# Value projections computed feature-major and turned to token-major by PE transposes, in the mLSTM and dilated-attention mixers

A Trainium2 kernel in raw Bass, reviewed for correctness before it was run.

## The reference

~~~python
import math
import jax, jax.numpy as jnp
from jax import lax
import numpy as np
D_MODEL = 1024
BATCH = 1
SEQ = 512
DEPTH = 2
N_MIXERS = 2
N_SUB = 3
D_FF = 2816
MLSTM_HEADS = 8
MLSTM_DQK = D_MODEL // (2 * MLSTM_HEADS)
MLSTM_DV = D_MODEL // MLSTM_HEADS
MLSTM_CHUNK = 64
CONV_WIDTH = 4
MLSTM_QK_COLS = 2 * MLSTM_HEADS * MLSTM_DQK
MLSTM_V_COLS = MLSTM_HEADS * MLSTM_DV
MLSTM_PROJ = MLSTM_QK_COLS + 2 * MLSTM_V_COLS + 2 * MLSTM_HEADS
DIL_GROUPS = ((128, 1), (512, 4), (2048, 16))
N_GROUPS = len(DIL_GROUPS)
ATTN_HEADS = 8
ATTN_HEAD_DIM = D_MODEL // ATTN_HEADS
ATTN_PROJ = N_GROUPS * 3 * ATTN_HEADS * ATTN_HEAD_DIM
ALPHA = (2 * DEPTH) ** 0.25
BETA = (8 * DEPTH) ** -0.25
LN_EPS = 1e-5
RMS_EPS = 1e-6
N_MLSTM_LAYERS = (DEPTH + 1) // 2
N_ATTN_LAYERS = DEPTH // 2
kernel_name = 'hybrid_mlstm_dilated_attn_macaron_deepnorm_adaln'
def _layer_norm(x, g, b):
    xf = x.astype(jnp.float32)
    mu = xf.mean(-1, keepdims=True)
    var = jnp.square(xf - mu).mean(-1, keepdims=True)
    return ((xf - mu) * lax.rsqrt(var + LN_EPS) * g.astype(jnp.float32) + b.astype(jnp.float32)).astype(x.dtype)
def _swiglu(h, w_in, w_out):
    g, u = jnp.split(h @ w_in, 2, axis=-1)
    return (jax.nn.silu(g) * u) @ w_out
def _causal_dwconv(x, w):
    k_w, ch = w.shape
    xp = jnp.pad(x, ((0, 0), (k_w - 1, 0), (0, 0)))
    return lax.conv_general_dilated(xp, w[:, None, :].astype(x.dtype), window_strides=(1,), padding='VALID',
                                    dimension_numbers=('NWC', 'WIO', 'NWC'), feature_group_count=ch)
def _mlstm_cell_chunkwise(q, k, v, i_pre, log_f):
    B, S, H, DK = q.shape
    DV = v.shape[-1]
    L = MLSTM_CHUNK
    nc = S // L
    def chunks(t):
        return jnp.moveaxis(t.reshape((B, nc, L, H) + t.shape[3:]), 3, 1)
    qc = chunks(q.astype(jnp.float32)) * (DK ** -0.5)
    kc = chunks(k.astype(jnp.float32))
    vc = chunks(v.astype(jnp.float32))
    ig = chunks(i_pre)
    bcum = jnp.cumsum(chunks(log_f), axis=-1)
    b_last = bcum[..., -1]
    a = b_last[..., None] - bcum + ig
    m_loc = a.max(-1)
    wa = jnp.exp(a - m_loc[..., None])
    c_loc = jnp.einsum('bhcl,bhclv,bhclk->bhcvk', wa, vc, kc)
    n_loc = jnp.einsum('bhcl,bhclk->bhck', wa, kc)
    def step(carry, inp):
        c_st, n_st, m_st = carry
        cl, nl, ml, bl = inp
        m_new = jnp.maximum(bl + m_st, ml)
        sp = jnp.exp(bl + m_st - m_new)
        sl = jnp.exp(ml - m_new)
        c_new = sp[..., None, None] * c_st + sl[..., None, None] * cl
        n_new = sp[..., None] * n_st + sl[..., None] * nl
        return (c_new, n_new, m_new), (c_st, n_st, m_st)
    init = (jnp.zeros((B, H, DV, DK), jnp.float32), jnp.zeros((B, H, DK), jnp.float32),
            jnp.zeros((B, H), jnp.float32))
    xs = (jnp.moveaxis(c_loc, 2, 0), jnp.moveaxis(n_loc, 2, 0), jnp.moveaxis(m_loc, 2, 0), jnp.moveaxis(b_last, 2, 0))
    _, (c_prev, n_prev, m_prev) = lax.scan(step, init, xs)
    c_prev = jnp.moveaxis(c_prev, 0, 2)
    n_prev = jnp.moveaxis(n_prev, 0, 2)
    m_prev = jnp.moveaxis(m_prev, 0, 2)
    causal = jnp.tril(jnp.ones((L, L), dtype=bool))
    dlog = jnp.where(causal, bcum[..., :, None] - bcum[..., None, :] + ig[..., None, :], -jnp.inf)
    inter_log = bcum + m_prev[..., None]
    m = jnp.maximum(inter_log, dlog.max(-1))
    sc = jnp.einsum('bhcik,bhcjk->bhcij', qc, kc) * jnp.exp(dlog - m[..., None])
    inter_w = jnp.exp(inter_log - m)
    num = jnp.einsum('bhcij,bhcjv->bhciv', sc, vc) + inter_w[..., None] * jnp.einsum('bhcik,bhcvk->bhciv', qc, c_prev)
    den = sc.sum(-1) + inter_w * jnp.einsum('bhcik,bhck->bhci', qc, n_prev)
    h = num / jnp.maximum(jnp.abs(den), jnp.exp(-m))[..., None]
    return jnp.moveaxis(h, 1, 3).reshape(B, S, H, DV)
def _mlstm_mixer(h, w_in, gate_bias, conv_w, head_gain, w_out):
    B, S, _ = h.shape
    proj = h @ w_in
    qk = proj[..., :MLSTM_QK_COLS]
    v = proj[..., MLSTM_QK_COLS:MLSTM_QK_COLS + MLSTM_V_COLS]
    o = proj[..., MLSTM_QK_COLS + MLSTM_V_COLS:MLSTM_QK_COLS + 2 * MLSTM_V_COLS]
    gates = proj[..., MLSTM_QK_COLS + 2 * MLSTM_V_COLS:].astype(jnp.float32) + gate_bias.astype(jnp.float32)
    qk = jax.nn.silu(_causal_dwconv(qk, conv_w))
    q = qk[..., :MLSTM_QK_COLS // 2].reshape(B, S, MLSTM_HEADS, MLSTM_DQK)
    k = qk[..., MLSTM_QK_COLS // 2:].reshape(B, S, MLSTM_HEADS, MLSTM_DQK)
    v = v.reshape(B, S, MLSTM_HEADS, MLSTM_DV)
    i_pre = gates[..., :MLSTM_HEADS]
    log_f = jax.nn.log_sigmoid(gates[..., MLSTM_HEADS:])
    ht = _mlstm_cell_chunkwise(q, k, v, i_pre, log_f)
    ht = ht * lax.rsqrt(jnp.mean(jnp.square(ht), axis=-1, keepdims=True) + RMS_EPS)
    ht = ht.reshape(B, S, MLSTM_V_COLS) * head_gain.astype(jnp.float32)
    y = jax.nn.sigmoid(o.astype(jnp.float32)) * ht
    return y.astype(h.dtype) @ w_out
def _dilated_window_attention(q, k, v, window, dilation):
    B, S, H, Dh = q.shape
    blk = window // dilation
    unit = blk * dilation
    s_pad = -(-S // unit) * unit
    nb = s_pad // unit
    def to_blocks(t):
        t = jnp.pad(t.astype(jnp.float32), ((0, 0), (0, s_pad - S), (0, 0), (0, 0)))
        t = jnp.swapaxes(t.reshape(B, s_pad // dilation, dilation, H, Dh), 1, 2)
        return t.reshape(B, dilation, nb, blk, H, Dh)
    def with_prev(t):
        prev = jnp.pad(t, ((0, 0), (0, 0), (1, 0), (0, 0), (0, 0), (0, 0)))[:, :, :-1]
        return jnp.concatenate([prev, t], axis=3)
    qb = to_blocks(q)
    kc = with_prev(to_blocks(k))
    vc = with_prev(to_blocks(v))
    s = jnp.einsum('brnqhd,brnkhd->brnhqk', qb, kc) * (Dh ** -0.5)
    qi = jnp.arange(blk)[:, None]
    ki = jnp.arange(2 * blk)[None, :]
    band = (ki >= qi) & (ki <= qi + blk)
    has_prev = (jnp.arange(nb) > 0)[:, None, None] | (ki >= blk)[None]
    mask = band[None] & has_prev
    s = jnp.where(mask[:, None], s, -jnp.inf)
    mx = s.max(-1, keepdims=True)
    e = jnp.exp(s - mx)
    den = e.sum(-1)
    o = jnp.einsum('brnhqk,brnkhd->brnqhd', e, vc) / jnp.swapaxes(den, 3, 4)[..., None]
    lse = jnp.swapaxes(mx[..., 0] + jnp.log(den), 3, 4)
    def from_blocks(t):
        t = t.reshape((B, dilation, s_pad // dilation) + t.shape[4:])
        t = jnp.swapaxes(t, 1, 2).reshape((B, s_pad) + t.shape[3:])
        return t[:, :S]
    return from_blocks(o), from_blocks(lse)
def _dilated_mixer(h, w_in, w_out):
    B, S, _ = h.shape
    proj = (h @ w_in).reshape(B, S, N_GROUPS, 3, ATTN_HEADS, ATTN_HEAD_DIM)
    outs, lses = [], []
    for g, (window, dilation) in enumerate(DIL_GROUPS):
        o_g, lse_g = _dilated_window_attention(proj[:, :, g, 0], proj[:, :, g, 1], proj[:, :, g, 2], window, dilation)
        outs.append(o_g)
        lses.append(lse_g)
    wts = jax.nn.softmax(jnp.stack(lses, 0), axis=0)
    o = jnp.sum(wts[..., None] * jnp.stack(outs, 0), axis=0)
    return o.reshape(B, S, ATTN_HEADS * ATTN_HEAD_DIM).astype(h.dtype) @ w_out
def _dense(key, fan_in, shape, scale=1.0):
    return jax.random.normal(key, shape, jnp.float32) * (scale * fan_in ** -0.5)
def setup_inputs(seed: int = 0) -> dict:
    key = jax.random.key(seed)
    ks = jax.random.split(key, 20)
    na, nb_ = N_MLSTM_LAYERS, N_ATTN_LAYERS
    x = jax.random.normal(ks[0], (BATCH, SEQ, D_MODEL), jnp.float32)
    c = jax.random.normal(ks[1], (BATCH, D_MODEL), jnp.float32)
    ada_w = _dense(ks[2], D_MODEL, (DEPTH, D_MODEL, N_SUB * 3 * D_MODEL), 0.1)
    ada_b = 0.01 * jax.random.normal(ks[3], (DEPTH, N_SUB * 3 * D_MODEL), jnp.float32)
    ln_g = 1.0 + 0.02 * jax.random.normal(ks[4], (DEPTH, N_SUB, D_MODEL), jnp.float32)
    ln_b = 0.02 * jax.random.normal(ks[5], (DEPTH, N_SUB, D_MODEL), jnp.float32)
    ffn_w_in = _dense(ks[6], D_MODEL, (DEPTH, 2, D_MODEL, 2 * D_FF))
    ffn_w_out = _dense(ks[7], D_FF, (DEPTH, 2, D_FF, D_MODEL), BETA)
    mlstm_w_in = jnp.concatenate([
        _dense(ks[8], D_MODEL, (na, D_MODEL, MLSTM_QK_COLS)),
        _dense(ks[9], D_MODEL, (na, D_MODEL, MLSTM_V_COLS), BETA),
        _dense(ks[10], D_MODEL, (na, D_MODEL, MLSTM_V_COLS + 2 * MLSTM_HEADS)),
    ], axis=-1)
    mlstm_gate_bias = jnp.concatenate([
        0.1 * jax.random.normal(ks[11], (na, MLSTM_HEADS), jnp.float32),
        3.0 + 3.0 * jax.random.uniform(ks[12], (na, MLSTM_HEADS), jnp.float32),
    ], axis=-1)
    mlstm_conv_w = _dense(ks[13], CONV_WIDTH, (na, CONV_WIDTH, MLSTM_QK_COLS))
    mlstm_head_gain = 1.0 + 0.02 * jax.random.normal(ks[14], (na, MLSTM_V_COLS), jnp.float32)
    mlstm_w_out = _dense(ks[15], MLSTM_V_COLS, (na, MLSTM_V_COLS, D_MODEL), BETA)
    qkv_scale = jnp.array([1.0, 1.0, BETA], jnp.float32)[:, None]
    attn_w_in = (_dense(ks[16], D_MODEL, (nb_, D_MODEL, N_GROUPS, 3, ATTN_HEADS * ATTN_HEAD_DIM)) * qkv_scale
                 ).reshape(nb_, D_MODEL, ATTN_PROJ)
    attn_w_out = _dense(ks[17], ATTN_HEADS * ATTN_HEAD_DIM, (nb_, ATTN_HEADS * ATTN_HEAD_DIM, D_MODEL), BETA)
    return {'x': x, 'c': c, 'ada_w': ada_w, 'ada_b': ada_b, 'ln_g': ln_g, 'ln_b': ln_b,
            'ffn_w_in': ffn_w_in, 'ffn_w_out': ffn_w_out, 'mlstm_w_in': mlstm_w_in,
            'mlstm_gate_bias': mlstm_gate_bias, 'mlstm_conv_w': mlstm_conv_w,
            'mlstm_head_gain': mlstm_head_gain, 'mlstm_w_out': mlstm_w_out,
            'attn_w_in': attn_w_in, 'attn_w_out': attn_w_out}
def reference(x, c, ada_w, ada_b, ln_g, ln_b, ffn_w_in, ffn_w_out, mlstm_w_in, mlstm_gate_bias,
              mlstm_conv_w, mlstm_head_gain, mlstm_w_out, attn_w_in, attn_w_out):
    B = x.shape[0]
    cond = jax.nn.silu(c)
    for layer in range(DEPTH):
        mod = (cond @ ada_w[layer] + ada_b[layer]).reshape(B, N_SUB, 3, 1, D_MODEL)
        def modulate(h, s):
            return h * (1.0 + mod[:, s, 1]) + mod[:, s, 0]
        def post(h, out, s, weight):
            return _layer_norm(ALPHA * h + weight * (1.0 + mod[:, s, 2]) * out, ln_g[layer, s], ln_b[layer, s])
        x = post(x, _swiglu(modulate(x, 0), ffn_w_in[layer, 0], ffn_w_out[layer, 0]), 0, 0.5)
        j = layer // N_MIXERS
        if layer % N_MIXERS == 0:
            y = _mlstm_mixer(modulate(x, 1), mlstm_w_in[j], mlstm_gate_bias[j], mlstm_conv_w[j],
                             mlstm_head_gain[j], mlstm_w_out[j])
        else:
            y = _dilated_mixer(modulate(x, 1), attn_w_in[j], attn_w_out[j])
        x = post(x, y, 1, 1.0)
        x = post(x, _swiglu(modulate(x, 2), ffn_w_in[layer, 1], ffn_w_out[layer, 1]), 2, 0.5)
    return x
_drawn_inputs = setup_inputs
def setup_inputs(seed=0):
    import zlib
    import numpy as np
    out = dict(_drawn_inputs(seed))
    spreads = {}
    factors = {'ada_b': 5.34, 'mlstm_head_gain': 8.0}
    for name, (base, spread) in spreads.items():
        noise = np.random.default_rng([zlib.crc32(name.encode()), seed]).standard_normal(out[name].shape)
        drawn = base * np.exp(spread * noise) if base else spread * noise
        out[name] = __import__('jax').numpy.asarray(drawn.astype(out[name].dtype))
    for name, factor in factors.items():
        out[name] = (out[name] * factor).astype(out[name].dtype)
    return out
~~~

## The kernel before

This version passed the check below.

Parts that the change does not touch are left out, as marked.

~~~python
import math
from contextlib import ExitStack
import concourse.bass as bass
from concourse import mybir
F32 = mybir.dt.float32
F32R = mybir.dt.float32r
ALU = mybir.AluOpType
ACT = mybir.ActivationFunctionType
AX = mybir.AxisListType
P = 128
D_MODEL = 1024
SEQ = 512
D_FF = 2816
DEPTH = 2
N_SUB = 3
NLAYERS = DEPTH * N_SUB
HEADS = 8
DQK = 64
KD = D_MODEL // P
NF = D_FF // P
NB = SEQ // P
ALPHA = (2 * DEPTH) ** 0.25
LN_EPS = 1e-5
RMS_EPS = 1e-6
V_COL = 2 * HEADS * DQK
O_COL = V_COL + D_MODEL
GATE_COL = O_COL + D_MODEL
GROUP_COLS = 3 * D_MODEL
DIL = 4
SCALE = P ** -0.5
MASKED = -1e30
RING = 4
ATT_RING = 3
K_CHUNKS = [(0, 8), (8, 8), (16, 6)]
FFN_UNITS = 2 * NF + len(K_CHUNKS) * KD
MLSTM_UNITS = 4 * KD
HEAD_UNITS = [(0, 0), (0, 1), (1, 0), (1, 1), (2, 0), (2, 1), (0, 2), (1, 2), (2, 2)]
ATT_HEAD_UNITS = len(HEAD_UNITS) * HEADS
FIRST = [0]
for _size in (FFN_UNITS, MLSTM_UNITS, FFN_UNITS, FFN_UNITS, ATT_HEAD_UNITS + KD, FFN_UNITS):
    FIRST.append(FIRST[-1] + _size)
N_UNITS = FIRST[-1]
ATT0, ATT1 = FIRST[4], FIRST[4] + ATT_HEAD_UNITS
CHUNK = 512
CHUNKS = N_SUB * 3 * D_MODEL // CHUNK
ADA_RING = 4
UPFRONT = 4
HALF = SEQ // 2
JOIN = (0, 0, 1, 3)
ATT_BLOCKS = 15
G1_COL, G2_COL = 7 * P, 11 * P
SEG = [0, 512, 896, 1152, 1280]
# ... lines 53 to 70 left out
def at(first, step, i):
    return Pos(first, step, i) if i is not None else Pos(first)
def pos(x):
    return x if isinstance(x, Pos) else Pos(x)
def wait(eng, sem, count):
    count = pos(count)
    if count.step:
        assert count.first > 0, "a wait in a loop must be for a positive count"
    elif count.first <= 0:
        return
    eng.wait_ge(sem, count.at)
def one(index):
    return bass.ds(pos(index).at, 1)
def slot_of(u):
    u = pos(u)
    return (u - ATT0) % ATT_RING if ATT0 <= u.first < ATT1 else u % RING
# ... lines 87 to 101 left out
def trunk(nc, x, c, ada_w, ada_b, ln_g, ln_b, ffn_w_in, ffn_w_out, mlstm_w_in, mlstm_gate_bias,
          mlstm_conv_w, mlstm_head_gain, mlstm_w_out, attn_w_in, attn_w_out, out):
    stack = ExitStack()
    with stack:
        def keep(ctx, name, shape, dt=F32):
            return ctx.enter_context(nc.sbuf_tensor(name, shape, dt))
        def sb(name, shape, dt=F32):
            return keep(stack, name, shape, dt)
        def sem(name):
            return stack.enter_context(nc.semaphore(name))
# ... lines 112 to 186 left out
        psum = stack.enter_context(nc.psum_tensor("psum", [P, 8, SEQ], F32))
        def y_of(h):
            return yv[:, h, :] if h < 2 else qk[:, h // 2 - 1 + (HEADS // 2) * (h % 2), :]
        decay_d = nc.dram_tensor("decay_d", [HEADS, SEG[NB] + SEQ], F32, kind="Internal").ap()
        joint_d = nc.dram_tensor("joint_d", [2, SEQ], F32, kind="Internal").ap()
        share_d = nc.dram_tensor("share_d", [SEQ], F32, kind="Internal").ap()
# ... lines 193 to 206 left out
        s_stat, s_mom, s_sd, s_rstd, s_bc = (sem("ln_sums"), sem("ln_moment_steps"), sem("ln_sd"),
                                             sem("ln_rstd"), sem("ln_rows_spread"))
        s_t, s_tn = sem("ln_centred"), sem("ln_normalised")
        s_ev = sem("projections_out")
        s_gin, s_gz, s_ghi, s_glo, s_gp = (sem("gate_w_in"), sem("gate_w_cleared"), sem("gate_w_high"),
                                           sem("gate_w_low"), sem("gates_multiplied"))
        s_gr, s_ga, s_row_st = sem("gate_row_steps"), sem("gate_row_act_steps"), sem("decay_stored")
        s_og, s_cx, s_qk = sem("output_gate_ready"), sem("conv_steps"), sem("qk_ready")
        s_cf = sem("conv_done")
        s_cT, s_cc = sem("ccol_transposed"), sem("ccol_ready")
        s_rb, s_rbc, s_dm = sem("decay_row_in"), sem("decay_masked"), sem("decay_matrix")
        s_S, s_SD, s_nd = sem("mlstm_scores"), sem("weighted_scores"), sem("num_den")
        s_ab = sem("den_abs")
        s_nsq, s_ms, s_dd, s_dsq, s_tt, s_sdm, s_rr, s_y1, s_y2, s_yh = (
            sem("num_squared"), sem("num_square_mean"), sem("den_bounded"), sem("den_squared"),
            sem("rms_sum"), sem("rms_root"), sem("rms_inverse"), sem("y_normed"), sem("y_gated"),
            sem("y_high"))
        s_yr = sem("y_ready")
        s_as, s_am, s_mxr, s_nb, s_ae = (sem("att_scores"), sem("att_masked"), sem("att_max"),
# ... lines 226 to 235 left out
        START = 2
        EV_START = 4
# ... lines 238 to 300 left out
        def _(sp):
            def load_unit(u):
                wait(sp, s_lo, units_before(u))
                src = unit_source(u)
                sp.dma_start(w_raw[:, slot_of(u), 0:src.shape[1], :], src).then_inc(s_raw[slot_of(u)], 16)
            def load_ada(ch, ks=range(KD)):
                ch = pos(ch)
                l = ch.first // CHUNKS
                for k in ks:
                    if ch.step or ch.first > UPFRONT or k >= ADA_RING:
                        wait(sp, s_ada, ch * KD + (k - ADA_RING + 1))
                    src = ada_w[l, k * P:(k + 1) * P, bass.ds(((ch - l * CHUNKS) * CHUNK).at, CHUNK)]
                    sp.dma_start(ada_t[:, k % ADA_RING, :], src).then_inc(s_ada_in[k % ADA_RING], 16)
            def load_first(k):
                sp.dma_start(ada_first[:, k, :], ada_w[0, k * P:(k + 1) * P, 0:UPFRONT * CHUNK]).then_inc(s_first[k], 16)
            def rows(dst, src):
                sp.dma_start(dst, src).then_inc(s_rows[0], 16)
            rows(rows_t[0:48, 0, :], ln_g.rearrange("l s (t q) -> (l s t) q", q=P))
            rows(rows_t[48:96, 0, :], ln_b.rearrange("l s (t q) -> (l s t) q", q=P))
# ... lines 320 to 378 left out
        def _(pool):
# ... lines 380 to 404 left out
            z_sums(0)
            pool.wait_ge(s_unit, FIRST[1])
            nc.gpsimd.memset(g_raw[:, :, :], 0.0).then_inc(s_gz, 1)
            pool.wait_ge(s_gz, 1)
# ... lines 409 to 416 left out
            pool.wait_ge(s_cT, 1)
            pool.wait_ge(s_qk, START + KD)
            pool.wait_ge(s_gp, 1)
            for h in range(HEADS):
# ... lines 421 to 432 left out
            def exchange(t):
# ... lines 434 to 436 left out
                nc.gpsimd.dma_start(nm[:, :, :], joint_d.rearrange("a (b p) -> p a b", p=P),
                                    allow_slow_non_contiguous=True).then_inc(s_pld, 16)
                wait(pool, s_nc, t * 8 + 8)
                nc.gpsimd.dma_start(share_d.rearrange("(b p) -> p b", p=P), f12[:, :],
                                    allow_slow_non_contiguous=True).then_inc(s_nst, 16)
                wait(pool, s_nst, t * 16 + 16)
                nc.gpsimd.dma_start(pf[:, :], share_d.rearrange("(i r) -> i r", r=NB)).then_inc(s_nld, 16)
# ... lines 444 to 448 left out
        def _(act):
            def high(u):
                s = slot_of(u)
                wait(act, s_raw[s], fill_of(u) * 16)
                wait(act, s_unit, units_before(u))
                nc.scalar.activation(w_hi[:, s], w_raw[:, s], ACT.Copy).then_inc(s_hi, 1)
            def square(n, d):
                wait(act, s_z, d + (z_before(n) + 1))
# ... lines 457 to 464 left out
            def ln_root(n, half):
                act.wait_ge(s_mom, 3 * (2 * n + half + 1))
                nc.scalar.activation(st[:, half, 3, :], st[:, half, 2, :], ACT.Sqrt, bias=eps_c[:, :]
                                     ).then_inc(s_sd, 1)
            def high_x(n, half, d, src):
                nc.scalar.activation(xh[:, d, cols_of(half)], src, ACT.Identity,
                                     bias=add_c[:, d + n * KD:d + n * KD + 1],
                                     scale=mul_c[:, d + n * KD:d + n * KD + 1]).then_inc(s_xhi, 1)
            def ln_tiles(n, half, ds):
                for d in ds:
                    src = ln_t[:, d % 2, :]
# ... lines 476 to 497 left out
            def ffn(n):
                u0, h0 = FIRST[n], NF * ffn_index[n]
                act.wait_ge(s_xnew, xnew_before(n))
                with act.Fori(0, NF // 2) as i:
                    for j in range(2):
                        f = Pos(j, 2, i)
                        u = Pos(u0 + 2 * j, 4, i)
                        wait(act, s_unit, u + 1)
                        wait(act, s_hl, f + (START + h0 - 1))
                        nc.scalar.activation(duo[:, j, :], psum[:, 2 * j, :], ACT.Silu).then_inc(s_sg, 1)
                        high(u + 4)
                        wait(act, s_gu, f + (START + h0 + 1))
                        nc.scalar.activation(hh[:, one(f), :], duo[:, j:j + 1, :], ACT.Copy).then_inc(s_hh, 1)
                        high(u + 5)
                for d in range(d0(n)):
# ... lines 513 to 528 left out
            def mlstm():
                n, u0, e0 = 1, FIRST[1], ev_before(1)
                act.wait_ge(s_xnew, xnew_before(n))
                act.wait_ge(s_gin, 32)
                nc.scalar.activation(g_hi[:, :, :], g_raw[:, :, :], ACT.Copy).then_inc(s_ghi, 1)
                for half in range(2):
                    for j in range(4):
                        m = 4 * half + j
                        act.wait_ge(s_unit, u0 + m + 1)
                        act.wait_ge(s_cf, m + START - 1)
                        nc.scalar.activation(duo[:, j % 2, :], psum[:, j, :], ACT.Copy).then_inc(s_ev, 1)
                        high(u0 + m + 4)
                        act.wait_ge(s_cf, m + START + 1)
                        nc.scalar.activation(qk[:, m, :], conv[:, j % 2, :], ACT.Silu).then_inc(s_qk, 1)
                    if half == 0:
                        gates()
                with act.Fori(0, 2) as i:
                    for j in range(4):
                        m = Pos(KD + j, 4, i)
                        wait(act, s_unit, m + (u0 + 1))
                        nc.scalar.activation(vtok[:, :, bass.ds(((m - KD) * P).at, P)],
                                             psum[:, j, :].rearrange("p (b q) -> p b q", q=P), ACT.Copy
                                             ).then_inc(s_ev, 1)
                        high(m + (u0 + 4))
                def gate_out(h):
                    act.wait_ge(s_unit, u0 + 2 * KD + h + 1)
                    nc.scalar.activation(sig[:, h, :], psum[:, 6, :], ACT.Copy).then_inc(s_ev, 1)
                    high(u0 + 2 * KD + h + 4)
                def decay_matrix(h):
                    if h >= 2:
                        act.wait_ge(s_nd, h - 1)
                    act.wait_ge(s_rbc, 4 * (h + 1))
# ... lines 561 to 584 left out
                def sigmoid(h):
                    nc.scalar.activation(sig[:, h, :], sig[:, h, :], ACT.Sigmoid).then_inc(s_og, 1)
                act.wait_ge(s_ev, e0 + 3 * KD - 1)
                for h in range(3):
                    sigmoid(h)
                gate_out(HEADS - 1)
                act.wait_ge(s_ev, e0 + 3 * KD)
                for h in range(HEADS):
                    act.wait_ge(s_y2, h + 1)
                    nc.scalar.activation(xh[:, h, :], y_of(h), ACT.Copy).then_inc(s_yh, 1)
                    if h + 3 < HEADS:
                        sigmoid(h + 3)
# ... lines 597 to 600 left out
            def attention():
                n, e0 = 4, ev_before(4)
                act.wait_ge(s_xnew, xnew_before(n))
                def head(t, prev):
                    for j in range(9):
                        m = t * 9 + j
                        g, which = HEAD_UNITS[j]
                        wait(act, s_unit, m + (ATT0 + 1))
                        src = psum[:, j % 3, :]
                        if which == 2:
                            src = src.rearrange("p (b q) -> p b q", q=P)
                            if g == 0:
                                wait(act, s_o, t)
                            dst = vt[:, g, :, :]
                        else:
                            if which == 0 and g == 0:
                                wait(act, s_as, t)
                            dst = (qT, kT)[which][:, g, :]
                            if g:
                                src = src.rearrange("p (i r) -> p r i", r=DIL)
                                dst = dst.rearrange("p (r i) -> p r i", r=DIL)
                        nc.scalar.activation(dst, src, ACT.Copy).then_inc(s_ev, 1)
                        high(m + (ATT0 + ATT_RING))
                        if prev is not None:
                            if j == 1:
                                token_exps(prev)
                            if j == 4:
                                prob_out(prev)
                            if j == 5:
                                out_copy(prev)
# ... lines 631 to 653 left out
                def prob_out(t):
                    wait(act, s_pt, t + 1)
                    for bank in (3, 5):
                        b0 = (bank - 3) * 4
                        nc.scalar.activation(probT[:, b0:b0 + 4, :].rearrange("p b q -> p (b q)"),
                                             psum[:, bank, :], ACT.Copy).then_inc(s_pta, 1)
                def out_copy(t):
                    wait(act, s_o, t + 1)
                    nc.scalar.activation(yn[:, :], psum[:, 7, :], ACT.Copy).then_inc(s_on, 1)
                def out_high(t):
                    wait(act, s_oe, t + 1)
                    nc.scalar.activation(yh[:, one(t), :], yn[:, :].unsqueeze(1), ACT.Copy).then_inc(s_yh, 1)
                head(Pos(0), None)
                with act.Fori(0, HEADS - 1) as i:
# ... lines 668 to 677 left out
                layer_norm(n)
            def rows(dst, src):
                act.dma_start(dst, src).then_inc(s_rows[1], 16)
            rows(rows_t[0:72, 1, :], ada_b[0].rearrange("(t q) -> t q", q=P))
            rows(rows_t[72:104, 1, :], mlstm_conv_w[0].rearrange("j (t q) -> (j t) q", q=P))
# ... lines 683 to 685 left out
            for d in range(KD):
                act.wait_ge(s_xT, d + 1)
                nc.scalar.activation(xres[:, d, :], psum[:, d % 4, :], ACT.Copy).then_inc(s_xnew, 1)
            for u in range(RING):
                high(u)
# ... lines 691 to 701 left out
            for b in range(NB):
                act.wait_ge(s_fT, 2 * b + 1)
                nc.scalar.activation(xtok[:, b, 0:SEQ], psum[:, 2 * b, :], ACT.Copy).then_inc(s_fo, 1)
        @block.vector
        def _(dve):
            def low(u):
                s = slot_of(u)
                wait(dve, s_hi, pos(u) + 1)
                nc.vector.tensor_tensor(w_lo[:, s], w_raw[:, s], w_hi[:, s].bitcast(F32),
                                        ALU.subtract).then_inc(s_lo, 1)
            def ada(ch, ks=range(KD)):
                ch = pos(ch)
# ... lines 714 to 749 left out
            def clear_sums(n):
                dve.wait_ge(s_der, der_before(n) + 1)
                nc.vector.memset(acc[:, 0, :], 0.0).then_inc(s_acc1, 1)
                nc.vector.memset(acc[:, 1, :], 0.0).then_inc(s_acc2, 1)
            def z_tile(n, d, bank, unit):
                dve.wait_ge(s_unit, unit + 1)
                dve.wait_ge(s_xnew, xnew_before(n))
                nc.vector.scalar_tensor_tensor(out=xres[:, d, :], in0=psum[:, bank, :],
# ... lines 758 to 785 left out
            def low_x(n, half, d, src):
# ... lines 787 to 791 left out
                nc.vector.tensor_tensor(xl[:, d, cols_of(half)], ln_m[:, d % 2, :],
                                        xh[:, d, cols_of(half)].bitcast(F32), ALU.subtract).then_inc(s_x, 1)
            def ln_tiles(n, half, ds):
                k = 2 * KD * n + KD * half
                for a in ds[::2]:
# ... lines 797 to 832 left out
            def ffn(n):
                u0, h0, c0 = FIRST[n], NF * ffn_index[n], ada_chunks(n)
                dve.wait_ge(s_x, 2 * (n + 1) * KD)
                def in_round(i, start, with_ada):
                    for j in range(2):
                        f = at(2 * start + j, 2, i)
                        u = at(u0 + 4 * start + 2 * j, 4, i)
                        wait(dve, s_sg, f + (h0 + 1))
                        wait(dve, s_unit, u + 2)
                        nc.vector.tensor_tensor(duo[:, j, :], duo[:, j, :], psum[:, 2 * j + 1, :],
                                                ALU.mult).then_inc(s_gu, 1)
                        low(u + 4)
                        wait(dve, s_hh, f + (h0 + 1))
                        wait(dve, s_gu, f + (START + h0 + 1))
                        nc.vector.tensor_tensor(hl[:, one(f), :], duo[:, j:j + 1, :],
                                                hh[:, one(f), :].bitcast(F32), ALU.subtract).then_inc(s_hl, 1)
# ... lines 849 to 908 left out
            def mlstm():
# ... lines 910 to 914 left out
                for half in range(2):
                    for j in range(4):
                        m, s = 4 * half + j, j % 2
                        dve.wait_ge(s_ev, ev_before(1) + m + 1)
                        dve.wait_ge(s_qk, m + START - 1)
                        tap = lambda k: cols[:, 1, 72 + KD * k + m:73 + KD * k + m]
                        nc.vector.tensor_scalar(conv[:, s, :], duo[:, s, :], tap(3), None, ALU.mult).then_inc(s_cx, 1)
                        for k in (1, 2, 3):
                            dve.wait_ge(s_cx, m * 3 + k)
# ... lines 924 to 928 left out
                    if half == 0:
                        gates()
                dve.wait_ge(s_cT, 1)
                nc.vector.tensor_copy(ccol[:, :, :], psum[:, 6, 0:NB * HEADS].rearrange("p (b h) -> p b h", h=HEADS)
                                      ).then_inc(s_cc, 1)
                with dve.Fori(0, 2) as i:
                    for j in range(4):
                        m = Pos(j, 4, i)
                        low(m + (u0 + KD + 4))
                derive(n, 1.0)
                def weigh(h):
                    dve.wait_ge(s_S, h + 1)
                    dve.wait_ge(s_dm, 4 * (h + 1))
                    for bank, lo, hi in ((0, SEG[0], SEG[1]), (1, SEG[1], SEG[2]), (2, SEG[2], SEG[4])):
                        nc.vector.scalar_tensor_tensor(out=dmat[:, h % 2, lo:hi], in0=psum[:, bank, 0:hi - lo],
                                                       scalar=DQK ** -0.5, in1=dmat[:, h % 2, lo:hi],
                                                       op0=ALU.mult, op1=ALU.mult).then_inc(s_SD, 1)
                clear_sums(n)
                low(u0 + 2 * KD + 4)
# ... lines 948 to 984 left out
                layer_norm(n)
            def attention():
                n = 4
                dve.wait_ge(s_x, 2 * (n + 1) * KD)
                def head(t, prev):
                    for j in range(9):
                        m = t * 9 + j
                        low(m + (ATT0 + ATT_RING))
                        if prev is not None:
                            if j == 1:
                                token_stats(prev)
                            if j == 3:
                                scale_prob(prev)
                            if j == 4:
                                prob_out(prev)
                            if j == 5:
                                out_join(prev)
                            if j == 6:
                                out_low(prev)
                        if j == 6:
                            mask_scores(t)
                        if j == 8:
                            class_stats(t)
                def mask_scores(t):
                    wait(dve, s_as, t + 1)
                    own = lambda n_b: mask[:, 1:2, :].broadcast_to([P, n_b, P])
                    def masked(lo, n_b, bank, col, m):
                        nc.vector.tensor_tensor(prob[:, lo:lo + n_b, :],
                                                psum[:, bank, col * P:(col + n_b) * P].rearrange(
                                                    "p (b q) -> p b q", q=P), m, ALU.add).then_inc(s_am, 1)
                    masked(0, 1, 3, 0, own(1))
                    masked(1, 2, 3, 1, mask[:, 0:2, :])
                    masked(3, 2, 4, 0, mask[:, 0:2, :])
# ... lines 1018 to 1074 left out
                def out_join(t):
                    wait(dve, s_on, t + 1)
                    y = yn[:, :].rearrange("p (i r) -> p i r", r=DIL)
                    nc.vector.tensor_tensor(y, y, psum[:, 3, :].rearrange("p (r i) -> p i r", r=DIL), ALU.add
                                            ).then_inc(s_oe, 1)
                def out_low(t):
                    wait(dve, s_yh, t + (HEADS + 1))
                    nc.vector.tensor_tensor(yl[:, one(t), :], yn[:, :].unsqueeze(1),
                                            yh[:, one(t), :].bitcast(F32), ALU.subtract).then_inc(s_yr, 1)
                head(Pos(0), None)
                with dve.Fori(0, HEADS - 1) as i:
                    head(Pos(1, 1, i), Pos(0, 1, i))
                t = Pos(HEADS - 1)
                derive(n, 1.0)
                low(ATT1 + ATT_RING)
                token_stats(t)
                clear_sums(n)
                scale_prob(t)
                prob_out(t)
                out_join(t)
                out_low(t)
                for d in range(d0(n)):
                    low(ATT1 + 4 + d)
                    z_tile(n, d, d, ATT1 + d)
                layer_norm(n)
            for k, (s, count) in enumerate(((s_z, START), (s_gu, START), (s_hl, START), (s_ev, EV_START), (s_cf, START),
                             (s_qk, START))):
                nc.vector.memset(token[:, k:k + 1], 0.0).then_inc(s, count)
            dve.wait_ge(s_colsT, 1)
            nc.vector.tensor_copy(cols[:, 0, 0:112], psum[:, 4, 0:112]).then_inc(s_cols, 1)
            dve.wait_ge(s_colsT, 3)
            nc.vector.tensor_copy(cols[:, 1, 0:104], psum[:, 5, 0:104]).then_inc(s_cols, 1)
            nc.vector.tensor_copy(cols[:, 2, 0:72], psum[:, 6, 0:72]).then_inc(s_cols, 1)
            dve.wait_ge(s_const, 7)
            nc.vector.tensor_reduce(sel4[:, :], ident[:, :].rearrange("p (a b) -> p b a", b=DIL), AX.X, ALU.add
                                    ).then_inc(s_mask, 1)
# ... lines 1111 to 1155 left out
        def _(pe):
            def products(u, k, out_ap, rh, rl, start, stop):
                s = slot_of(u)
                for w, r, first, last in ((w_hi, rh, True, False), (w_hi, rl, False, False), (w_lo, rh, False, True)):
                    mm = nc.tensor.matmul(out_ap, w[:, s, k, :], r, start=start and first, stop=stop and last)
                return mm
            def strip(u, bank, kts=KD, rh=xh, rl=xl, k0=0, start=True, stop=True):
                wait(pe, s_lo, pos(u) + 1)
                for k in range(kts):
                    mm = products(u, k, psum[:, bank, :], rh[:, k0 + k, :], rl[:, k0 + k, :],
                                  start and k == 0, stop and k == kts - 1)
                mm.then_inc(s_unit, 1)
            def token_strip(u, bank, stride=1):
                wait(pe, s_lo, pos(u) + 1)
                s = slot_of(u)
                for b in range(NB):
                    t = slice(b * P, (b + 1) * P) if stride == 1 else slice(b, SEQ, stride)
                    for k in range(KD):
                        for r, w, first, last in ((xh, w_hi, True, False), (xl, w_hi, False, False),
                                                  (xh, w_lo, False, True)):
                            mm = nc.tensor.matmul(psum[:, bank, b * P:(b + 1) * P], r[:, k, t], w[:, s, k, :],
                                                  start=first and k == 0, stop=last and k == KD - 1)
                mm.then_inc(s_unit, 1)
            def first_strips(n, count):
                for half in range(2):
                    c = cols_of(half)
                    for k in range(KD):
                        pe.wait_ge(s_x, 2 * KD * n + KD * half + k + 1)
                        for j in range(count):
                            joins = half == 0 and k == JOIN[j]
                            if half == 0 and k < JOIN[j]:
                                continue
                            if joins:
                                pe.wait_ge(s_lo, FIRST[n] + j + 1)
                            for kk in range(k + 1) if joins else (k,):
                                mm = products(FIRST[n] + j, kk, psum[:, j, c], xh[:, kk, c], xl[:, kk, c],
                                              kk == 0, kk == KD - 1)
                            if half and k == KD - 1:
                                mm.then_inc(s_unit, 1)
                        if half == 0 and n > 0:
                            if k == 1:
# ... lines 1197 to 1199 left out
            def halves(n, first_unit, rh, rl):
                units = [(i, q) for i in range(tail(n)) for q in range(tail_units(n) // tail(n))]
                per = len(units) // tail(n)
                for half in range(2):
                    c = cols_of(half)
                    for a, (i, q) in enumerate(units):
                        k0, kt = K_CHUNKS[q] if n in ffn_index else (0, KD)
                        bank = tail_bank(n, half, i)
                        if half == 0:
                            pe.wait_ge(s_lo, first_unit + a + 1)
                        if q == 0:
                            read = d0(n) + i - 1 if half == 0 else d0(n) + (0 if n in ffn_index else i + 1)
# ... lines 1212 to 1215 left out
                        if half:
                            mm.then_inc(s_unit, 1)
                        elif q == per - 1:
                            mm.then_inc(s_tail, 1)
# ... lines 1220 to 1225 left out
            def mod_sum(ch):
                wait(pe, s_ada, pos(ch) * KD + KD)
                for j in range(4):
                    mm = nc.tensor.matmul(psum[:, 7, j:j + 1], ada_acc[:, j * P:(j + 1) * P], ones[:, 0:1],
# ... lines 1230 to 1254 left out
            def ffn(n):
# ... lines 1256 to 1258 left out
                def in_round(i, start, with_ada):
                    for j in range(2):
                        wait(pe, s_gu, Pos(h0 + 2 * start + j + 1, 2, i))
                        strip(Pos(u0 + 4 * start + 4 + 2 * j, 4, i), 2 * j)
                        strip(Pos(u0 + 4 * start + 5 + 2 * j, 4, i), 2 * j + 1)
# ... lines 1264 to 1283 left out
            def mlstm():
# ... lines 1285 to 1292 left out
                for j in range(4):
                    pe.wait_ge(s_ev, e0 + j + 1)
                    strip(u0 + 4 + j, j)
                pe.wait_ge(s_gr, 7 + 2 * NB)
                for b in range(NB):
                    mm = nc.tensor.transpose(psum[:, 6, b * HEADS:(b + 1) * HEADS],
                                             grow[:, 6, b * P:(b + 1) * P], ident[0:HEADS, 0:HEADS])
                mm.then_inc(s_cT, 1)
                with pe.Fori(0, 2) as i:
                    for j in range(4):
                        m = Pos(KD + j, 4, i)
                        wait(pe, s_ev, m + (e0 - 3))
                        token_strip(m + u0, j)
                def gate_strip(h):
                    if h == 0:
                        pe.wait_ge(s_cc, 1)
                    else:
                        pe.wait_ge(s_ev, e0 + 2 * KD + h)
                    strip(u0 + 2 * KD + h, 6)
                def scores(h):
                    a, o = h // 2, DQK * (h % 2)
                    if h >= 1:
                        pe.wait_ge(s_SD, 3 * h)
                    for b in range(NB):
                        bank, col = ((0, 0), (1, 0), (2, 0), (2, 2 * P))[b]
                        mm = nc.tensor.matmul(psum[:, bank, col:col + SEQ - b * P],
                                              qk[o:o + DQK, HEADS // 2 + a, b * P:(b + 1) * P],
                                              qk[o:o + DQK, a, b * P:], start=True, stop=True)
                    mm.then_inc(s_S, 1)
                pe.wait_ge(s_qk, START + KD)
                pe.wait_ge(s_ev, e0 + 2 * KD)
                gate_strip(0)
                scores(0)
                gate_strip(1)
                for h in range(HEADS):
                    s = h % 2
                    pe.wait_ge(s_SD, 3 * (h + 1))
                    if h >= 2:
                        pe.wait_ge(s_y1, h - 1)
                    for b in range(NB):
# ... lines 1333 to 1345 left out
                    if h >= 1:
                        pe.wait_ge(s_tt, h)
                    nc.tensor.matmul(psum[:, 7, :], ones[:, :], nsq[:, :], start=True, stop=True).then_inc(s_ms, 1)
                gate_strip(HEADS - 1)
                pe.wait_ge(s_y1, HEADS)
                for k in range(HEADS):
                    pe.wait_ge(s_yr, k + 1)
                    for d in range(4):
# ... lines 1354 to 1356 left out
                        if k == start:
                            pe.wait_ge(s_lo, u0 + 3 * KD + d + 1)
                        for kk in range(k + 1) if k == start else (k,):
                            mm = products(u0 + 3 * KD + d, kk, psum[:, d, :], xh[:, kk, :], xl[:, kk, :],
                                          kk == 0, kk == HEADS - 1)
                        if k == HEADS - 1:
                            mm.then_inc(s_unit, 1)
                for d in range(4, d0(n)):
                    strip(u0 + 3 * KD + d, d)
                halves(n, u0 + 3 * KD + d0(n), xh, xl)
            def attention():
                n, e0 = 4, ev_before(4)
                def head(t, prev):
                    for j in range(9):
                        m = t * 9 + j
                        if prev is not None or j >= ATT_RING:
                            wait(pe, s_ev, m + (e0 - 2))
                            if j < 6:
                                strip(m + ATT0, j % 3)
                            else:
                                token_strip(m + ATT0, j % 3, DIL if j > 6 else 1)
                        if prev is not None:
                            if j == 4:
                                prob_turn(prev)
                            if j == 5:
                                values(prev)
                        if j == 6:
                            scores(t)
                def scores(t):
                    wait(pe, s_ev, t * 9 + (e0 + 6))
                    wait(pe, s_oe, t)
                    for b in range(NB):
                        lo = max(b - 1, 0)
                        bank, col = ((3, 0), (3, 1), (4, 0), (4, 2))[b]
                        nc.tensor.matmul(psum[:, bank, col * P:(col + b + 1 - lo) * P],
                                         qT[:, 0, b * P:(b + 1) * P], kT[:, 0, lo * P:(b + 1) * P],
                                         start=True, stop=True)
                    for g in (1, 2):
# ... lines 1395 to 1398 left out
                def prob_turn(t):
                    wait(pe, s_sc, t * 3 + 3)
                    for b in range(ATT_BLOCKS):
                        mm = nc.tensor.transpose(psum[:, 3 + b // 4, (b % 4) * P:(b % 4 + 1) * P], prob[:, b, :],
                                                 ident[:, :])
                    mm.then_inc(s_pt, 1)
                def values(t):
                    wait(pe, s_pta, t * 2 + 2)
                    wait(pe, s_ptd, t * 2 + 2)
                    for b in range(NB):
                        dst = psum[:, 7, b * P:(b + 1) * P]
                        if b:
                            nc.tensor.matmul(dst, vt[:, 0, b - 1, :], probT[:, 2 * b - 1, :], start=True, stop=False)
                        nc.tensor.matmul(dst, vt[:, 0, b, :], probT[:, 2 * b, :], start=(b == 0), stop=True)
                    for b in range(NB):
                        dst = psum[:, 3, b * P:(b + 1) * P]
                        nc.tensor.matmul(dst, vt[:, 1, b, :], probT[:, 7 + b, :], start=True, stop=False)
                        mm = nc.tensor.matmul(dst, vt[:, 2, b, :], probT[:, 11 + b, :], start=False, stop=True)
                    mm.then_inc(s_o, 1)
                first_strips(n, ATT_RING)
                head(Pos(0), None)
                with pe.Fori(0, HEADS - 1) as i:
                    head(Pos(1, 1, i), Pos(0, 1, i))
                t = Pos(HEADS - 1)
                pe.wait_ge(s_ev, e0 + ATT_HEAD_UNITS)
                pe.wait_ge(s_lo, ATT1 + 3)
                for k in range(HEADS - 1):
                    pe.wait_ge(s_yr, HEADS + k + 1)
                    for d in range(3):
                        products(ATT1 + d, k, psum[:, d, :], yh[:, k, :], yl[:, k, :], k == 0, False)
                prob_turn(t)
                values(t)
                pe.wait_ge(s_yr, 2 * HEADS)
                for d in range(3):
                    products(ATT1 + d, HEADS - 1, psum[:, d, :], yh[:, HEADS - 1, :], yl[:, HEADS - 1, :],
                             False, True).then_inc(s_unit, 1)
                for d in range(3, d0(n)):
                    strip(ATT1 + d, d, KD, yh, yl)
# ... lines 1437 to 1473 left out
GATE_ROW_STEPS = 7 + 3 * NB
_INS = ['x', 'c', 'ada_w', 'ada_b', 'ln_g', 'ln_b', 'ffn_w_in', 'ffn_w_out', 'mlstm_w_in', 'mlstm_gate_bias',
        'mlstm_conv_w', 'mlstm_head_gain', 'mlstm_w_out', 'attn_w_in', 'attn_w_out']
def kernel(**inputs):
# ... lines 1478 to 1483 left out
    for name in _INS:
        a = _np.ascontiguousarray(inputs[name])
        arrays[f"in_{name}"] = a
        args.append(nc.dram_tensor(f"in_{name}", a.shape, _mybir.dt.from_np(a.dtype), kind="ExternalInput").ap())
    args.append(nc.dram_tensor("out_0", (1, SEQ, D_MODEL), F32, kind="ExternalOutput").ap())
# ... lines 1489 to 1492 left out
~~~

## The change

The value projections stop using the token-stationary `token_strip`, which issues four times as many small matmuls, and use the ordinary 512-column `strip`. ScalarE copies each feature-major result into `duo`, permuting columns by residue class for the dilated groups. TensorE then transposes the four 128-column blocks, and VectorE copies the bank into `vtok` or `vt`. Two new semaphores, `s_vt` (turned) and `s_vc` (copied), carry the handshakes in both mixers.

~~~diff
--- before.py
+++ after.py
@@ -212,8 +212,9 @@
                                            sem("gate_w_low"), sem("gates_multiplied"))
         s_gr, s_ga, s_row_st = sem("gate_row_steps"), sem("gate_row_act_steps"), sem("decay_stored")
         s_og, s_cx, s_qk = sem("output_gate_ready"), sem("conv_steps"), sem("qk_ready")
         s_cf = sem("conv_done")
+        s_vt, s_vc = sem("v_transposed"), sem("v_ready")
         s_cT, s_cc = sem("ccol_transposed"), sem("ccol_ready")
         s_rb, s_rbc, s_dm = sem("decay_row_in"), sem("decay_masked"), sem("decay_matrix")
         s_S, s_SD, s_nd = sem("mlstm_scores"), sem("weighted_scores"), sem("num_den")
         s_ab = sem("den_abs")
@@ -545,11 +546,10 @@
                 with act.Fori(0, 2) as i:
                     for j in range(4):
                         m = Pos(KD + j, 4, i)
                         wait(act, s_unit, m + (u0 + 1))
-                        nc.scalar.activation(vtok[:, :, bass.ds(((m - KD) * P).at, P)],
-                                             psum[:, j, :].rearrange("p (b q) -> p b q", q=P), ACT.Copy
-                                             ).then_inc(s_ev, 1)
+                        wait(act, s_vt, m - KD + (START - 1))
+                        nc.scalar.activation(duo[:, j % 2, :], psum[:, j, :], ACT.Copy).then_inc(s_ev, 1)
                         high(m + (u0 + 4))
                 def gate_out(h):
                     act.wait_ge(s_unit, u0 + 2 * KD + h + 1)
                     nc.scalar.activation(sig[:, h, :], psum[:, 6, :], ACT.Copy).then_inc(s_ev, 1)
@@ -606,20 +606,19 @@
                         m = t * 9 + j
                         g, which = HEAD_UNITS[j]
                         wait(act, s_unit, m + (ATT0 + 1))
                         src = psum[:, j % 3, :]
-                        if which == 2:
-                            src = src.rearrange("p (b q) -> p b q", q=P)
-                            if g == 0:
-                                wait(act, s_o, t)
-                            dst = vt[:, g, :, :]
-                        else:
+                        if g:
+                            src = src.rearrange("p (i r) -> p r i", r=DIL)
+                        if which < 2:
                             if which == 0 and g == 0:
                                 wait(act, s_as, t)
                             dst = (qT, kT)[which][:, g, :]
-                            if g:
-                                src = src.rearrange("p (i r) -> p r i", r=DIL)
-                                dst = dst.rearrange("p (r i) -> p r i", r=DIL)
+                        else:
+                            wait(act, s_vt, t * 3 + (START + KD + g - 1))
+                            dst = duo[:, g % 2, :]
+                        if g:
+                            dst = dst.rearrange("p (r i) -> p r i", r=DIL)
                         nc.scalar.activation(dst, src, ACT.Copy).then_inc(s_ev, 1)
                         high(m + (ATT0 + ATT_RING))
                         if prev is not None:
                             if j == 1:
@@ -934,8 +933,12 @@
                 with dve.Fori(0, 2) as i:
                     for j in range(4):
                         m = Pos(j, 4, i)
                         low(m + (u0 + KD + 4))
+                        wait(dve, s_vt, m + (START + 1))
+                        nc.vector.tensor_copy(vtok[:, :, bass.ds((m * P).at, P)],
+                                              psum[:, 4 + j % 2, :].rearrange("p (b q) -> p b q", q=P)
+                                              ).then_inc(s_vc, 1)
                 derive(n, 1.0)
                 def weigh(h):
                     dve.wait_ge(s_S, h + 1)
                     dve.wait_ge(s_dm, 4 * (h + 1))
@@ -990,8 +993,10 @@
                     for j in range(9):
                         m = t * 9 + j
                         low(m + (ATT0 + ATT_RING))
                         if prev is not None:
+                            if j == 0:
+                                v_tokens(prev, 2)
                             if j == 1:
                                 token_stats(prev)
                             if j == 3:
                                 scale_prob(prev)
@@ -1002,10 +1007,17 @@
                             if j == 6:
                                 out_low(prev)
                         if j == 6:
                             mask_scores(t)
+                        if j == 7:
+                            v_tokens(t, 0)
                         if j == 8:
+                            v_tokens(t, 1)
                             class_stats(t)
+                def v_tokens(t, g):
+                    wait(dve, s_vt, t * 3 + (START + KD + g + 1))
+                    nc.vector.tensor_copy(vt[:, g, :, :], psum[:, 7, :].rearrange("p (b q) -> p b q", q=P)
+                                          ).then_inc(s_vc, 1)
                 def mask_scores(t):
                     wait(dve, s_as, t + 1)
                     own = lambda n_b: mask[:, 1:2, :].broadcast_to([P, n_b, P])
                     def masked(lo, n_b, bank, col, m):
@@ -1084,8 +1096,9 @@
                 head(Pos(0), None)
                 with dve.Fori(0, HEADS - 1) as i:
                     head(Pos(1, 1, i), Pos(0, 1, i))
                 t = Pos(HEADS - 1)
+                v_tokens(t, 2)
                 derive(n, 1.0)
                 low(ATT1 + ATT_RING)
                 token_stats(t)
                 clear_sums(n)
@@ -1097,9 +1110,9 @@
                     low(ATT1 + 4 + d)
                     z_tile(n, d, d, ATT1 + d)
                 layer_norm(n)
             for k, (s, count) in enumerate(((s_z, START), (s_gu, START), (s_hl, START), (s_ev, EV_START), (s_cf, START),
-                             (s_qk, START))):
+                             (s_vt, START), (s_vc, START), (s_qk, START))):
                 nc.vector.memset(token[:, k:k + 1], 0.0).then_inc(s, count)
             dve.wait_ge(s_colsT, 1)
             nc.vector.tensor_copy(cols[:, 0, 0:112], psum[:, 4, 0:112]).then_inc(s_cols, 1)
             dve.wait_ge(s_colsT, 3)
@@ -1163,19 +1176,8 @@
                 wait(pe, s_lo, pos(u) + 1)
                 for k in range(kts):
                     mm = products(u, k, psum[:, bank, :], rh[:, k0 + k, :], rl[:, k0 + k, :],
                                   start and k == 0, stop and k == kts - 1)
-                mm.then_inc(s_unit, 1)
-            def token_strip(u, bank, stride=1):
-                wait(pe, s_lo, pos(u) + 1)
-                s = slot_of(u)
-                for b in range(NB):
-                    t = slice(b * P, (b + 1) * P) if stride == 1 else slice(b, SEQ, stride)
-                    for k in range(KD):
-                        for r, w, first, last in ((xh, w_hi, True, False), (xl, w_hi, False, False),
-                                                  (xh, w_lo, False, True)):
-                            mm = nc.tensor.matmul(psum[:, bank, b * P:(b + 1) * P], r[:, k, t], w[:, s, k, :],
-                                                  start=first and k == 0, stop=last and k == KD - 1)
                 mm.then_inc(s_unit, 1)
             def first_strips(n, count):
                 for half in range(2):
                     c = cols_of(half)
@@ -1298,12 +1300,23 @@
                     mm = nc.tensor.transpose(psum[:, 6, b * HEADS:(b + 1) * HEADS],
                                              grow[:, 6, b * P:(b + 1) * P], ident[0:HEADS, 0:HEADS])
                 mm.then_inc(s_cT, 1)
                 with pe.Fori(0, 2) as i:
+                    def turn(j):
+                        h = Pos(j, 4, i)
+                        wait(pe, s_ev, h + (e0 + KD + 1))
+                        wait(pe, s_vc, h + (START - 1))
+                        for b in range(NB):
+                            mm = nc.tensor.transpose(psum[:, 4 + j % 2, b * P:(b + 1) * P],
+                                                     duo[:, j % 2, b * P:(b + 1) * P], ident[:, :])
+                        mm.then_inc(s_vt, 1)
                     for j in range(4):
                         m = Pos(KD + j, 4, i)
                         wait(pe, s_ev, m + (e0 - 3))
-                        token_strip(m + u0, j)
+                        strip(m + u0, j)
+                        if j >= 1:
+                            turn(j - 1)
+                    turn(3)
                 def gate_strip(h):
                     if h == 0:
                         pe.wait_ge(s_cc, 1)
                     else:
@@ -1319,9 +1332,9 @@
                                               qk[o:o + DQK, HEADS // 2 + a, b * P:(b + 1) * P],
                                               qk[o:o + DQK, a, b * P:], start=True, stop=True)
                     mm.then_inc(s_S, 1)
                 pe.wait_ge(s_qk, START + KD)
-                pe.wait_ge(s_ev, e0 + 2 * KD)
+                pe.wait_ge(s_vc, START + KD)
                 gate_strip(0)
                 scores(0)
                 gate_strip(1)
                 for h in range(HEADS):
@@ -1370,19 +1383,31 @@
                     for j in range(9):
                         m = t * 9 + j
                         if prev is not None or j >= ATT_RING:
                             wait(pe, s_ev, m + (e0 - 2))
-                            if j < 6:
-                                strip(m + ATT0, j % 3)
-                            else:
-                                token_strip(m + ATT0, j % 3, DIL if j > 6 else 1)
+                            strip(m + ATT0, j % 3)
                         if prev is not None:
+                            if j == 0:
+                                turn(prev, 2)
                             if j == 4:
                                 prob_turn(prev)
                             if j == 5:
                                 values(prev)
                         if j == 6:
                             scores(t)
+                        if j == 7:
+                            turn(t, 0)
+                        if j == 8:
+                            turn(t, 1)
+                def turn(t, g):
+                    wait(pe, s_ev, t * 9 + (e0 + 7 + g))
+                    wait(pe, s_vc, t * 3 + (START + KD + g))
+                    if g == 0:
+                        wait(pe, s_on, t)
+                    for b in range(NB):
+                        mm = nc.tensor.transpose(psum[:, 7, b * P:(b + 1) * P], duo[:, g % 2, b * P:(b + 1) * P],
+                                                 ident[:, :])
+                    mm.then_inc(s_vt, 1)
                 def scores(t):
                     wait(pe, s_ev, t * 9 + (e0 + 6))
                     wait(pe, s_oe, t)
                     for b in range(NB):
@@ -1404,8 +1429,9 @@
                     mm.then_inc(s_pt, 1)
                 def values(t):
                     wait(pe, s_pta, t * 2 + 2)
                     wait(pe, s_ptd, t * 2 + 2)
+                    wait(pe, s_vc, t * 3 + (START + KD + 3))
                     for b in range(NB):
                         dst = psum[:, 7, b * P:(b + 1) * P]
                         if b:
                             nc.tensor.matmul(dst, vt[:, 0, b - 1, :], probT[:, 2 * b - 1, :], start=True, stop=False)
@@ -1419,8 +1445,9 @@
                 head(Pos(0), None)
                 with pe.Fori(0, HEADS - 1) as i:
                     head(Pos(1, 1, i), Pos(0, 1, i))
                 t = Pos(HEADS - 1)
+                turn(t, 2)
                 pe.wait_ge(s_ev, e0 + ATT_HEAD_UNITS)
                 pe.wait_ge(s_lo, ATT1 + 3)
                 for k in range(HEADS - 1):
                     pe.wait_ge(s_yr, HEADS + k + 1)
~~~

## The check

The check is the build for the chip, then a run in the instruction-level simulator with its race detector on. The run must end, and the outputs must be finite and agree with the reference within bounds. The ways it can end:

A. it passes
B. a data race: two accesses to the same memory (SBUF, PSUM or DRAM) that nothing orders, a PSUM bank conflict among them
C. a semaphore race: a wait that different increments can meet, or an increment or clear that is not ordered with a wait and can change what the wait sees
D. deadlock or hang: instructions wait on each other for ever, whether the build finds the cycle, the simulator stops, or the run times out
E. NaN or inf turns up in an output or on the way
F. wrong values: finite, but they differ from the reference by more than the check allows
G. a read of memory that was never written or still holds another tile's data, or an access out of bounds
H. the build refuses the kernel: no space, an operand or instruction that the hardware rules do not allow, or a check of the builder such as low-precision accumulation
I. the chip stops the program with an error

## The review, before the run

**mLSTM, `duo`.** ScalarE writes slot `j % 2` and `turn` reads it. The wait `m - KD + (START - 1)` means turn h-2 is done: START + (h-2) + 1 = h + 1. At h = 0 the earlier user is the convolution. ScalarE already waited for `s_cf` >= 7 + START + 1 = 10, which is all eight convolutions, so `duo` is free.

**mLSTM, banks 4 and 5.** `turn` waits for `s_vc` >= h + 1, so copy h-2 has left that bank. VectorE waits for `m + (START + 1)`, which is turn m itself. The later heads reach PE only after `s_vc` >= START + KD = 10, all eight copies. Turn 7 itself waits for `s_ev` >= e0 + 16, so replacing the old `s_ev` wait still protects banks 0 to 3 before `scores`.

**mLSTM progress.** PE runs strips 8 and 9, turn 0, strip 10, turn 1, strip 11, turns 2 and 3. Turn 3 needs copy 1, which follows `low(u0+13)`. That needs `high(u0+13)`, issued once strip 9 is consumed. Strip 12 needs `low(u0+12)`, which precedes copy 0. The second trip closes the same way, and copy 7 needs only turn 7 and `high(u0+19)`.

**Attention, `duo`.** The slots per head are 0, 1, 0, so g = 0 reuses the slot of the previous head's g = 2. The `s_vt` wait covers only the turn two back, so this is the doubtful place. ScalarE first waits for `s_unit` of strip j = 6. PE issued `turn(prev, 2)` at j = 0 of that head, and matmuls complete in program order (the Trainium skill, "TensorE: Matmul & The Clock Gate"). The reuse is therefore ordered. For g = 2 the wait covers turn (t, 0), and for g = 1 it covers more than the last head's g = 1.

**Attention, bank 7.** Each turn waits for the preceding copy, `t * 3 + (START + KD + g)`. `turn(t, 0)` also waits for `s_on` >= t, the read of the previous output. `values` waits for `t * 3 + (START + KD + 3)`, so the g = 2 copy has left the bank and `vt` is complete. At the last head that is 21 + 13 = 34 = 10 + 24, exactly the total of increments.

**`vt` overwrite.** The removed ScalarE wait on `s_o` is replaced by order on PE. `v_tokens(t, 0)` needs `turn(t, 0)`, which comes after `values(prev)`.

**Attention progress.** VectorE at j = 7 needs `turn(t, 0)`, hence ScalarE's `out_copy(prev)` at j = 5, hence `values(prev)`. That needs `v_tokens(prev, 2)`, which VectorE did at j = 0. `v_tokens(t, 1)` stands before `class_stats`, so `turn(prev, 2)` never waits for the statistics. The tail has `turn(t, 2)` and `v_tokens(t, 2)` in matching places.

**Start counts.** VectorE adds 2 to `s_vt` before it adds 2 to `s_vc`. PE's first turn waits on `s_vc`, so its increments cannot overtake the start value. Every looped wait has a positive first count.

**Layout.** For g > 0, `duo` holds column r*128 + i for token 4i + r. Block b turns into partition i of class b, the same as the old `slice(b, SEQ, stride)`. For g = 0 and the mLSTM, the blocks are plain token blocks. All 512 columns are written before the transposes read them.

**Numerics.** The same three split products are accumulated over the same k. The fp32 transpose has the form already used for `prob`.

**Least trusted.** Three hidden points remain.
- `token` now needs eight columns, and its shape is not shown.
- Omitted Pool lines run beside the value loop once `s_qk` reaches START + KD. They would race if they wrote `duo`. Their three waits look like the release of `conv`, the gate weights and `grow`, while `duo` also serves the FFN.
- An omitted call of `token_strip` would fail the build. None is visible.

Chances: A 0.78, B 0.08, C 0.02, D 0.04, E 0.01, F 0.02, G 0.02, H 0.03, I 0.00.

Forecast: A

## The result

The version passed the check.

## Why

The change holds because the new handoffs are ordered, with one exception by a semaphore at the right count or by order on TensorE alone. The exception is a count that is short by one, and order on TensorE makes it good. The counts below use START = 2 and KD = 8.

**`duo` in attention.** Each head uses slots 0, 1, 0, through `dst = duo[:, g % 2, :]`. ScalarE waits with `wait(act, s_vt, t * 3 + (START + KD + g - 1))`. For g = 0 that is 3t + 9, which turn (t-1, 1) already meets, while slot 0 was last read by turn (t-1, 2), which brings the count to 3t + 10.

The missing step is supplied by `wait(act, s_unit, m + (ATT0 + 1))`; the wait on `s_o` in `out_copy(prev)`, at j = 5 on ScalarE, is another edge that gives it. In head t, TensorE issues `turn(prev, 2)` at j = 0 and the g = 0 value strip at j = 6. That strip's completion therefore stands behind the read. Moving that turn past j = 5 would break more than this: `values(prev)` would stand first and wait for an `s_vc` count that needs the later turn.

**Bank 7 in attention.** Three turns per head and the output share it. `wait(pe, s_vc, t * 3 + (START + KD + g))` means the preceding copy is done. For g = 1 and g = 2 no other line shown gives that order. With a count one lower, TensorE could overwrite the bank while VectorE was still reading it, a data race.

Before `turn(t, 0)`, `wait(pe, s_on, t)` protects the previous output. The wait on `s_ev` also stands behind `out_copy(prev)` in ScalarE's program order.

**`vt`.** `values` waits for 3t + 13, all three copies of head t. At t = 7 this is 34 = 10 + 24, the total of increments. VectorE's later `prob_out` copies, whose lines are left out but which `s_ptd` appears to count, would give the same order a second time. The copies of head t follow turns that TensorE issues after `values(prev)`, so removing ScalarE's wait on `s_o` leaves no gap.

**mLSTM.** Banks 4 and 5 alternate. `wait(pe, s_vc, h + (START - 1))` means copy h-2 is done. VectorE waits for `m + (START + 1)`, which is turn m itself; one less would let it read before its own turn had finished. After the loop, `pe.wait_ge(s_vc, START + KD)` asks for 10, which is 2 + 8.

**Start counts.** The first looped waits on `s_vt` and `s_vc` begin at 1. Without START they would begin at -1, and `assert count.first > 0` would stop the build.

**Values.** For g > 0, column r*128 + i of `duo` holds token 4i + r, so block b turns into class b, as `slice(b, SEQ, stride)` gave. Block order is unchanged for g = 0 and the mLSTM.

**Not settled.** The pass does not show which of two overlapping edges is needed. No version with a wait removed was run, so the slips above are read from the code, not run. The shape of `token` and the omitted Pool lines are not printed; the pass shows only that nothing in them tripped the check.

## On a chip

A run on a chip is not shown. The bank handoffs rest on completion order: the Trainium skill, in "PSUM — Partial Sum Buffer", says that two engines on one bank and quadrant at once raise an error on the hardware, and the code separates TensorE from VectorE there with `s_vt` and `s_vc`. Whether the new path is faster is not shown either.

## The review in hindsight

The forecast was right. The deciding step was at `duo` in attention: the review saw that "the `s_vt` wait covers only the turn two back". It did not stop at the short count, but looked for another edge and found it in "ScalarE first waits for `s_unit` of strip j = 6", with `turn(prev, 2)` issued earlier at j = 0.

The progress traces covered both mixers, with the first mLSTM trip followed step by step and the second taken to close the same way, and with the tail's `turn(t, 2)` and `v_tokens(t, 2)` matched. The three hidden points it named could not be closed from the lines printed, and the pass shows that none of them failed.

One refinement: in the mLSTM it credits the `s_vt` wait alone for `duo`. TensorE's order gives that protection as well, since turn h-2 is issued before strip h and ScalarE waits for that strip's `s_unit`.

## What to carry to other kernels

When a buffer rotates through an odd number of uses over two slots, work out the reuse distance at the seam between loop trips; it can differ from the distance inside a trip. If a semaphore count looks one short there, look for a second wait on the same engine whose increment stands behind the read in the other engine's program order before calling it a race. Then check that the other engine completes those instructions in program order and that the increment sits on an engine instruction; matmuls on TensorE complete in order, but DMAs in general do not. When one engine's copy is split into copy, transpose and copy, check each new handoff in both directions: data ready, and slot or bank free.
